# A change to a kernel

A Trainium2 kernel in raw Bass. Each change is traced through the code before it is run; then its result is given, and at the end why.

## The inputs

From the reference program:

~~~python
D_MODEL = 1024
BATCH = 1
SEQ = 256
DEPTH = 2
HEAD_DIM = 64
N_HEADS = D_MODEL // HEAD_DIM
ATTN_WIDTH = N_HEADS * HEAD_DIM
ATTN_SCALE = HEAD_DIM ** -0.5
N_MIXERS = 4
Q_BLOCK = 128
ROW_CHUNK = 128
REL_BUCKETS = 32
REL_MAX_DIST = 2048
DILATED_PAIRS = ((128, 1), (512, 4), (2048, 16))
SB_CLIP = 60.0
NSA_KV_HEADS = 4
NSA_GROUP = N_HEADS // NSA_KV_HEADS
NSA_KV_WIDTH = NSA_KV_HEADS * HEAD_DIM
NSA_CMP_LEN = 32
NSA_CMP_STRIDE = 16
NSA_CMP_HIDDEN = 256
NSA_SEL_BLOCK = 64
NSA_TOP_N = 16
NSA_WINDOW = 512
MOBA_BLOCK = 256
MOBA_TOP_K = 3
N_EXPERTS = 16
N_GROUPS = 4
EXPERTS_PER_GROUP = N_EXPERTS // N_GROUPS
MOE_TOP_K = 2
D_EXPERT = 256
MOE_BLOCK = 256
DEEPNORM_ALPHA = (2 * DEPTH) ** 0.25
DEEPNORM_BETA = (8 * DEPTH) ** -0.25
LN_EPS = 1e-5
NEG_INF = -1e30
FORCED_SCORE = 1e9
GROUP_HEADS = 4
GROUP_WIDTH = D_MODEL // N_GROUPS
HEAD_DIM_2 = GROUP_WIDTH // GROUP_HEADS
MIX_WIDTH = N_GROUPS * GROUP_WIDTH
CONV_WIDTH = 3
RWKV_DECAY_RANK = 64
RET_CHUNK = 128
def setup_inputs(seed=0):
    out = dict(first_inputs(seed))
    for name, value in second_inputs(seed + 1).items():
        if name != "x":
            out[name + "_2"] = value
    return out
def setup_inputs(seed=0):
    import zlib
    import numpy as np
    out = dict(_drawn_inputs(seed))
    spreads = {}
    factors = {'ffn1_norm_2': 3.624,
     'rwkv_w2_f_2': 8.0,
     'rwkv_w2_b_2': 8.0,
     'rwkv_a0_f_2': 4.785,
     'rwkv_a0_b_2': 4.973,
     'rwkv_a2_f_2': 4.368,
     'rwkv_a2_b_2': 4.38,
     'rwkv_k_k_2': 21.942,
     'rwkv_k_a_2': 5.891,
     'rwkv_lnx_g_2': 8.0,
     'rwkv_lnx_b_2': 30.454,
     'ret_gn_g_2': 7.527,
     'mla_q_a_norm_2': 8.0,
     'mla_kv_a_norm_2': 8.0,
     'ffn2_norm_2': 5.382,
     'final_norm_2': 8.29}
    for name, (base, spread) in spreads.items():
        noise = np.random.default_rng([zlib.crc32(name.encode()), seed]).standard_normal(out[name].shape)
        drawn = base * np.exp(spread * noise) if base else spread * noise
        out[name] = jnp.asarray(drawn.astype(out[name].dtype))
    for name, factor in factors.items():
        out[name] = (out[name] * factor).astype(out[name].dtype)
    return out
~~~

## The kernel

This version passes the check below. Parts that the changes do not touch are left out, as marked.

~~~python
from contextlib import ExitStack
import concourse.bass as bass
import numpy as np
from concourse import mybir
F32 = mybir.dt.float32
F32R = mybir.dt.float32r
I32 = mybir.dt.int32
U32 = mybir.dt.uint32
ALU = mybir.AluOpType
ACT = mybir.ActivationFunctionType
AX_X = mybir.AxisListType.X
P = 128
SEQ = 256
TILES = SEQ // P
D = 1024
KC = D // P
HD = 64
HEADS = 16
PAIRS = HEADS // 2
GROUPS = 3
# ... lines 21 to 23 left out
EXPERTS, EXPERT_FF = 16, 256
GROUP = 4
PARTS = 5
EUNIT = 2 * D
# ... lines 28 to 30 left out
UNIT = 3 * KC * P
SLOTS = 4
NEG = -1e30
SB_CLIP = 60.0
CH = 64
MIX_HEADS = 4
U_CHUNKS = 30
# ... lines 38 to 85 left out
    out["eps"] = np.tile(np.array([[1e-5, 1e-6, 64e-5, 1.0, 0.0]]), (P, 1))
# ... lines 87 to 102 left out
    out["before"] = np.tile(lower4.reshape(1, 16), (P, 1))
# ... lines 104 to 107 left out
K_IOTA, K_SEL, K_ROW, K_TRI, K_ONE, K_GRP, N_PLACE = 0, 640, 656, 661, 725, 789, 795
# ... lines 109 to 132 left out
        down = f["exp_w_down"][l].reshape(EXPERTS, 1, 2, P, D).transpose(0, 1, 3, 2, 4).reshape(EXPERTS, 1, P, EUNIT)
# ... lines 134 to 178 left out
        self.units = 0
    def take(self, n, parts=True):
        out = []
        self.units += n if parts else 0
        for _ in range(n):
            out.append((self.next, self.count[self.next]))
            self.count[self.next] += 1
            self.next = (self.next + 1) % SLOTS
        return out
# ... lines 188 to 190 left out
def build_kernel(nc, d, out):
    ctx = ExitStack()
    consts = constants()
    with ctx:
# ... lines 195 to 221 left out
        rowv = place("rowv", plan["rowv"], [P, 2, D])
        stat = place("stat", plan["stat"], [P, TILES, 16])
        lead = place("lead", plan["lead"], [P, TILES, 4])
        zero = place("zero", plan["zero"], [P, 512], mybir.dt.bfloat16)
        scratch = place("scratch", plan["scratch"], [P, 22016])
        psum = ctx.enter_context(nc.psum_tensor("psum", [P, 8, 512], F32))
        rel_dram = nc.dram_tensor("rel_dram", [HEADS, GROUPS * 3 * P], F32, kind="Internal").ap()
# ... lines 229 to 232 left out
        eps = {k: T["eps"][:, i:i + 1] for i, k in enumerate(("ln", "rms", "gn", "one", "zero"))}
        def carve(at, *shape):
            size = int(np.prod(shape))
            v = scratch[:, at:at + size]
            names = "abcd"[:len(shape)]
            if len(shape) == 1:
                return v
            return v.rearrange(f"p ({' '.join(names)}) -> p {' '.join(names)}",
                               **{n: s for n, s in zip(names[1:], shape[1:])})
        glu_c = carve(0, 2, 2, SEQ)
        glu_t = carve(1024, SLOTS, SEQ)
        glu_hi = place("glu_hi", plan["scratch"] + 2048, [P, SLOTS, SEQ], F32R)
        glu_lo = place("glu_lo", plan["scratch"] + 3072, [P, SLOTS, SEQ], F32R)
        hn = carve(4096, TILES, D)
        router_w = early[:, 2048:2176].rearrange("p (k e) -> p k e", k=KC)
        router_b = early[:, 2176:2192]
        router_s = place("router_s", plan["small"] + 2192, [P, KC * 32 + 96], F32R)
        xg_gap = plan["scratch"] - plan["xT_hi"]
        xg_size = xg_gap + PARTS * D
        xg = bass.AP(tensor=place("xg", plan["xT_hi"], [P, xg_size], F32R)[:].tensor, offset=0,
                     ap=[[xg_size, P], [xg_gap, 2], [1, PARTS * D]])
        xg = xg.rearrange("p w (c k n) -> p w c k n", c=PARTS, k=KC)
        yg = xg.rearrange("p w c k n -> p w c (k n)")
        places = place("places", plan["oT"] + D, [P, N_PLACE])
# ... lines 257 to 286 left out
        ring_free = [sem(f"ring_free{i}") for i in range(SLOTS)]
# ... lines 288 to 291 left out
        rowv_full, rowv_used = sem("rowv_full"), sem("rowv_used")
        acc_ready = sem("acc_ready")
        acc_used = sem("acc_used")
        var_ready, dev_ready = sem("var_ready"), sem("dev_ready")
        rows_ready = sem("rows_ready")
        turned, turned_used = sem("turned"), sem("turned_used")
        high_ready, low_ready = sem("high_ready"), sem("low_ready")
        o_high, o_low = sem("o_high"), sem("o_low")
# ... lines 300 to 312 left out
        ex_y_high, ex_y_low = sem("ex_y_high"), sem("ex_y_low")
# ... lines 314 to 322 left out
        acc = psum[:, 4:8, :].rearrange("p (t n) c -> p t (n c)", t=TILES)
        def load_units(sp, units, n, floats, first_waits=None):
# ... lines 325 to 351 left out
        DIL_V = GROUPS
        def load_dilated(sp):
# ... lines 354 to 356 left out
            with sp.Fori(1, PAIRS) as p:
                for u in (0, DIL_V, 1, 2):
                    if u == DIL_V:
                        sp.wait_ge(v_ready, p * TILES)
                        src = d["dil_v"][bass.ds(p, 1)]
                    else:
                        sp.wait_ge(qk_ready, p * GROUPS + (u + 1 - GROUPS))
                        src = d["dil_qk"].rearrange("a g p n -> (a g) p n")[bass.ds(p * GROUPS + u, 1)]
# ... lines 365 to 378 left out
        sync_ring, pe_ring, act_ring, dve_ring = Ring(), Ring(), Ring(), Ring()
# ... lines 380 to 383 left out
        def act_split(j, i=0, floats=UNIT):
            s = (act_ring.next + j) % SLOTS
            nc.scalar.wait_ge(ring_full[s], i * 16 + 16 * (act_ring.count[s] + j // SLOTS + 1))
            nc.scalar.copy(ring_hi[:, s, 0:floats], ring[:, s, 0:floats]).then_inc(high_ready, 1)
        def dve_split(j, i=0, floats=UNIT):
            s = (dve_ring.next + j) % SLOTS
            nc.vector.wait_ge(high_ready, i * SLOTS + (dve_ring.units + j + 1))
            nc.vector.tensor_tensor(ring_lo[:, s, 0:floats], ring[:, s, 0:floats],
                                    ring_hi[:, s, 0:floats].bitcast(F32), ALU.subtract).then_inc(low_ready, 1)
# ... lines 393 to 396 left out
        class Uses:
            def __init__(self):
# ... lines 399 to 451 stand in the diff
                     .then_inc(rows_ready, 1)
# ... lines 453 to 455 left out
            for side in range(2 if flip else 1):
                x_hi, x_lo = ((xT_hi, xT_lo), (xTr_hi, xTr_lo))[side]
                for b in range(4):
                    u.turned += 1
# ... lines 460 to 466 stand in the diff
                            last = v.scalar_tensor_tensor(out=lo, in0=src, scalar=gain[:, 2 * b + c:2 * b + c + 1],
                                                          in1=hi, op0=ALU.mult, op1=ALU.subtract)
# ... lines 469 to 480 stand in the diff
                    else:
                        nc.scalar.wait_ge(acc_used, 2 * u.acc + t + 1)
                    nc.scalar.activation(hn[:, t, :], x[:, t, :], ACT.Square, accum_out=lead[:, t, 0:1])
                    nc.scalar.drain()
                    nc.scalar.activation(lead[:, t, 2:3], lead[:, t, 0:1], ACT.Sqrt, bias=eps["rms"],
                                         scale=1.0 / D).then_inc(dev_ready, 1)
            if ln or rms:
                u.acc += 1
            for side in range((2 if flip else 1) if turn else 0):
                x_hi = (xT_hi, xTr_hi)[side]
                for b in range(4):
# ... lines 492 to 545 stand in the diff
            for u in units:
                s, turn = slots[u]
                nc.tensor.wait_ge(ring_full[s], 16 * (turn + 1))
                if first and u == units[0]:
                    nc.tensor.wait_ge(acc_used, 2 * pe_u.acc)
                for c in range(2):
                    k = 2 * u + c
                    if ready is not None:
                        nc.tensor.wait_ge(ready[c], value)
                    for t in range(TILES):
                        for n in range(2):
                            last = nc.tensor.matmul(
# ... lines 558 to 563 stand in the diff
              .then_inc(acc_ready, 1)
            pe_u.acc += 1
        def act_output(u, ready, value):
            nc.scalar.wait_ge(ready, value)
            nc.scalar.copy(xT_hi[:, 2 * u:2 * u + 2, :], oT[:, 2 * u:2 * u + 2, :]).then_inc(o_high, 1)
            act_u.o += 1
        def dve_output(u):
            dve_u.o += 1
            nc.vector.wait_ge(o_high, dve_u.o)
            nc.vector.tensor_tensor(xT_lo[:, 2 * u:2 * u + 2, :], oT[:, 2 * u:2 * u + 2, :],
                                    xT_hi[:, 2 * u:2 * u + 2, :].bitcast(F32), ALU.subtract).then_inc(o_low, 1)
        glu_done = {"pe": 0, "act": 0, "dve": 0}
        def steps(engine, n, body):
# ... lines 577 to 580 left out
            for j in range(rest):
# ... lines 582 to 592 stand in the diff
                                         xT_both[:, :, k, :], start=(k == 0), stop=False)
# ... lines 594 to 600 stand in the diff
                    tok = slice(t * P, (t + 1) * P)
                    for h in range(2):
# ... lines 603 to 609 stand in the diff
                down(i, j)
            if pe_u.acc:
# ... lines 612 to 625 stand in the diff
            def silu(i, j):
                b = j % 2
                nc.scalar.wait_ge(gate_up, i * SLOTS + (base + j + 1))
                nc.scalar.copy(glu_c[:, b, :, :], psum[:, 2 * b:2 * b + 2, SEQ:2 * SEQ]).then_inc(cross_copied, 1)
# ... lines 630 to 643 left out
        def dve_glu(chunks, more=True):
# ... lines 645 to 659 left out
            def step(i, j):
                hidden(i, j)
                dve_split(j + 2, i)
            steps(v, chunks - 2, step)
            hidden(0, chunks - 2)
            dve_ring.take(chunks)
# ... lines 666 to 673 stand in the diff
            **{n: s for n, s in zip("bcd"[:len(shape) - 1], shape[1:])}) if len(shape) > 1 else rt[:, at:at + shape[0]]
# ... lines 675 to 704 left out
        Y_ORDER = (2, 3, 4, 0, 1)
# ... lines 706 to 713 left out
        def load_experts(sp, l):
# ... lines 715 to 718 left out
            for e, u in SPLIT_ORDER:
# ... lines 720 to 722 left out
                src = d["moe_w"][l, :, j, u][bass.ds(group[g], 1)].rearrange("o p n -> (o p) n")
                sp.dma_start(ring_flat[:, unit_cols_of(e, u)], src).then_inc(unit_full(e, u), 16)
# ... lines 725 to 731 left out
        def ex_act_split(l, e, u):
            loaded = act_ring.count[e % 2 * 2 + u] if u < 2 else N_EX // 2 * l
            nc.scalar.wait_ge(unit_full(e, u), 16 * (loaded + e // 2 + 1))
            nc.scalar.copy(high_flat[:, unit_cols_of(e, u)], ring_flat[:, unit_cols_of(e, u)]).then_inc(high_ready, 1)
        def ex_dve_split(l, e, u):
            cols = unit_cols_of(e, u)
            nc.vector.wait_ge(high_ready, dve_ring.units + SPLIT_AT[e, u] + 1)
            nc.vector.tensor_tensor(low_flat[:, cols], ring_flat[:, cols], high_flat[:, cols].bitcast(F32),
                                    ALU.subtract).then_inc(low_ready, 1)
        def split_router():
# ... lines 742 to 747 left out
            v.tensor_tensor(cols[:, :, 1, :], router_w, cols[:, :, 0, :].bitcast(F32), ALU.subtract)\
             .then_inc(router_split, 1)
        def pool_places(l):
            nc.gpsimd.wait_ge(o_low, 4 * (l + 1))
            nc.gpsimd.dma_start(places[:], d["places"]).then_inc(places_loaded, 16)
# ... lines 753 to 760 stand in the diff
            last.then_inc(logits_raw, 1)
# ... lines 762 to 769 left out
            tri, one = bf(K_TRI), bf(K_ONE)
# ... lines 771 to 774 left out
            pe.matmul(psum[:, 1, 72:76], one, g_hot[:, 1, :], start=False, stop=True).then_inc(group_counts, 1)
# ... lines 776 to 882 left out
        def pe_experts(l):
            pe = nc.tensor
            def gates(i):
                c, e, j = STEPS[i]
                for k in range(KC):
                    u = k // (KC // 2)
                    if k % (KC // 2) == 0:
                        pe.wait_ge(low_ready, pe_ring.units + SPLIT_AT[e, u] + 1)
                    at = unit_cols_of(e, u).start + k % (KC // 2) * 512
                    last = products(psum[:, 6, :], xg[:, 0, c, k, :], xg[:, 1, c, k, :],
                                    high_flat[:, at:at + 512], low_flat[:, at:at + 512],
                                    start=(k == 0), stop=(k == KC - 1))
                last.then_inc(ex_gates, 1)
# ... lines 896 to 900 left out
            def down(i):
                c, e, j = STEPS[i]
                pe.wait_ge(low_ready, pe_ring.units + SPLIT_AT[e, 2] + 1)
                pe.wait_ge(ex_t_low, N_STEPS * l + i + 1)
                if i == 0:
                    pe.wait_ge(picked_copied, 2 * KC * (l + 1))
                if j == 0 and c > 2:
                    pe.wait_ge(ex_y_low, PARTS * l + c - 2)
                for n in range(2):
                    for h in range(2):
                        at = unit_cols_of(e, 2).start + n * D + h * 512
                        last = products(psum[:, Y_BANK[c] + h, :], ht_hi[:, n, :], ht_lo[:, n, :],
                                        high_flat[:, at:at + 512], low_flat[:, at:at + 512],
                                        start=(j == 0 and n == 0), stop=(j == GROUP - 1 and n == 1))
                last.then_inc(ex_down, 1)
# ... lines 916 to 924 left out
            gates(0)
            pick_singles()
            turn_hidden(0)
            for i in range(1, N_STEPS):
                gates(i)
                down(i - 1)
# ... lines 931 to 946 stand in the diff
            return i == 0 or STEPS[i - 1][1] != STEPS[i][1]
        def is_pair(e):
            return EXPERT_ORDER[e][0] == 0
        def act_experts(l):
            act = nc.scalar
            def take_picked(k):
                act.wait_ge(picked, 2 * KC * l + k + 1)
                if k < KC:
                    src = psum[:, (0, 2, 3, 4, 5)[k % 5], :].rearrange("p (w c n) -> p w c n", w=2, c=2)
                    act.copy(xg[:, :, 0:2, k, :], src).then_inc(picked_copied, 1)
                else:
                    n = 2 * ((k - KC) % 3)
                    src = psum[:, n:n + 2, 0:3 * P].rearrange("p w (c n) -> p w c n", c=3)
                    act.copy(xg[:, :, 2:5, k - KC, :], src).then_inc(picked_copied, 1)
# ... lines 961 to 963 left out
            def high(i):
                act.wait_ge(ex_turned, N_STEPS * l + i + 1)
                act.copy(ht_hi[:].rearrange("p c n -> p (c n)"), psum[:, 7, 0:SEQ]).then_inc(ex_t_high, 1)
# ... lines 967 to 998 left out
        def dve_experts(l):
# ... lines 1000 to 1009 left out
            def take_y(i):
                c, e, j = STEPS[i]
                if j == GROUP - 1:
                    v.wait_ge(ex_y_high, PARTS * l + Y_ORDER.index(c) + 1)
                    v.tensor_tensor(yg[:, 1, c, :].rearrange("p (h n) -> p h n", h=2), psum[:, Y_BANK[c]:Y_BANK[c] + 2, :],
                                    yg[:, 0, c, :].bitcast(F32).rearrange("p (h n) -> p h n", h=2), ALU.subtract)\
                     .then_inc(ex_y_low, 1)
# ... lines 1017 to 1027 left out
            for i in range(1, N_STEPS):
# ... lines 1029 to 1043 left out
                if i == N_STEPS - 1:
                    experts_done(dve_ring)
# ... lines 1046 to 1052 stand in the diff
            nc.tensor.wait_ge(early_loaded, 32)
            nc.tensor.wait_ge(zero_ready, 1)
            for g in range(GROUPS):
                last = nc.tensor.matmul(psum[0:HEADS, 4 + g, 0:3 * P], rel_tab[0:BUCKETS + 1, :],
                                        hot[0:BUCKETS + 1, g * 3 * P:(g + 1) * 3 * P], start=True, stop=True)
# ... lines 1058 to 1069 stand in the diff
                                        start=(k == 0), stop=(k == KC - 1))
                last.then_inc(qk_ready, 1)
            def project_v(p, t):
                if t == 0:
                    pe.wait_ge(low_ready, SLOTS * p + (unit_turn(DIL_V) + 1))
                if not (isinstance(p, int) and p == 0 and t == 0):
                    pe.wait_ge(v_copied, TILES * p + t)
                for k in range(KC):
                    tok, cols = slice(t * P, (t + 1) * P), slice(k * GROUPS * P, (k + 1) * GROUPS * P)
# ... lines 1079 to 1082 left out
            def scores(p, u, par):
# ... lines 1084 to 1088 left out
                for g in range(GROUPS):
                    dst = psum[:, 4, g * P:(g + 1) * P] if t == 0 else psum[:, 2 + g // 2, g % 2 * SEQ:(g % 2 + 1) * SEQ]
# ... lines 1091 to 1116 left out
            def body(p, par, more):
                qk = lambda g: more and project_qk(p + 1, g)
                vv = lambda t: more and project_v(p + 1, t)
                scores(p, 0, par); scores(p, 1, par); qk(0)
                turn_probs(p, 0, par); scores(p, 2, par); vv(0)
# ... lines 1122 to 1129 stand in the diff
            project_qk(0, 1)
            project_qk(0, 2)
# ... lines 1132 to 1151 left out
        def dve_dilated():
# ... lines 1153 to 1157 left out
            def biased_max(p, u, par):
# ... lines 1159 to 1163 left out
                if t == 0:
                    src = psum[:, 4, 0:3 * P].rearrange("p (g c) -> p g c", g=GROUPS)
                    bias = bias_sb[:, par, a, :].rearrange("p (g c) -> p g c", g=GROUPS)[:, :, P:SEQ]
# ... lines 1167 to 1274 left out
        def pool_rows(n, rows=2):
            if n:
                nc.gpsimd.wait_ge(rowv_used, n)
            nc.gpsimd.dma_start(rowv[:, 0:rows, :], d["row_vectors"][2 * n:2 * n + rows].partition_broadcast(P))\
                .then_inc(rowv_full, 16)
        def pool_bias():
            pool = nc.gpsimd
            pool.wait_ge(rel_stored, 16)
            def load(p, par):
                for a in range(2):
                    src = bass.AP(tensor=rel_dram.tensor, offset=p * (2 * GROUPS * 3 * P) + a * GROUPS * 3 * P,
# ... lines 1286 to 1294 left out
        def pe_sticks():
            pe = nc.tensor
            units = pe_ring.units
            slots = pe_ring.take(PAIRS)[:SLOTS]
            def project_qk(p):
                s, _ = slots[p % SLOTS]
                pe.wait_ge(low_ready, units + p + 1)
                if not (isinstance(p, int) and p == 0):
# ... lines 1303 to 1308 stand in the diff
                                        start=(k == 0), stop=(k == KC - 1))
                last.then_inc(qk_ready, 1)
            def project_v(p):
                s, _ = slots[p % SLOTS]
                if not (isinstance(p, int) and p == 0):
                    pe.wait_ge(v_copied, TILES * PAIRS + p)
                for t in range(TILES):
                    for k in range(KC):
                        tok, cols = slice(t * P, (t + 1) * P), slice(k * 384 + 2 * P, k * 384 + 3 * P)
# ... lines 1318 to 1321 left out
            def scores(p, a):
# ... lines 1323 to 1328 left out
                first = pe.matmul(psum[:, 2 + a, 0:P], q[:, 0:P], k[:, P:SEQ], start=True, stop=True)
                if a == 0:
                    first.then_inc(ring_free[slots[p % SLOTS][0]], 1)
# ... lines 1332 to 1337 left out
            def weigh(p, a):
                par = p % 2
                if a == 0:
                    pe.wait_ge(v_copied, TILES * PAIRS + p + 1)
                    if not isinstance(p, int) or p:
                        pe.wait_ge(o_copied, PAIRS + p)
                pe.wait_ge(probsT_copied, 4 * PAIRS + p * 2 + (a + 1))
                for t, blocks in enumerate((((0, 1),), ((1, 0), (2, 1)))):
                    for n, (b, kt) in enumerate(blocks):
                        last = pe.matmul(psum[a * HD:(a + 1) * HD, 7, t * P:(t + 1) * P],
                                         sb_v[:, par, kt * P + a * HD:kt * P + (a + 1) * HD],
# ... lines 1349 to 1355 stand in the diff
            project_qk(1)
# ... lines 1357 to 1366 left out
        def dve_sticks():
# ... lines 1368 to 1383 left out
            def suffix(p, a):
# ... lines 1385 to 1393 left out
                v.tensor_tensor(sb_p[:, a, :], sb_z[:, a, :], sb_r[:, a, :], ALU.subtract).then_inc(sb_minus, 1)
# ... lines 1395 to 1398 left out
            def chain(p, low=None):
                clip(p, 0); clip(p, 1)
                if low is not None:
                    split(low)
# ... lines 1403 to 1408 stand in the diff
            for p in range(PAIRS):
# ... lines 1410 to 1422 left out
        def act_sticks():
            act = nc.scalar
            def take_qk(p, par):
                act.wait_ge(qk_ready, GROUPS * PAIRS + p + 1)
                act.copy(sb_qk[:, par, :], psum[:, 0, :]).then_inc(qk_copied, 1)
# ... lines 1428 to 1569 left out
        def pe_inputs(l):
            pe = nc.tensor
            def body(i, units, first, slots):
                for u in range(units):
                    s, turn = slots[u]
                    pe.wait_ge(low_ready, 4 * i + (base + first // 3 + u + 1))
                    for c in range(3):
                        m = 3 * u + c
                        if first + m >= 28:
                            continue
# ... lines 1580 to 1585 stand in the diff
                        last.then_inc(u_ready, 1)
                    pe.matmul(psum[0:1, 4, 0:1], zero[:, 0:1], zero[:, 0:1], start=True, stop=True)\
                      .then_inc(ring_free[s], 1)
                n = min(3 * units, 28 - first)
                pe.wait_ge(u_copied_v, 6 * i + 14 * l + (first + n) // 2)
                pe.wait_ge(u_copied_a, 6 * i + 14 * l + (first + n) // 2)
            base = pe_ring.units
            slots = pe_ring.take(U_CHUNKS // 3)
# ... lines 1594 to 1596 left out
        def take_inputs(engine, copy, odd, copied, split, l):
            def body(i, n, first):
                for m in range(odd, n, 2):
                    engine.wait_ge(u_ready, 12 * i + 28 * l + first + m + 1)
                    dst = uT[:, first + m, :] if isinstance(i, int) else \
                        uT[:, bass.ds(i * 12 + m, 1), :].rearrange("p o n -> p (o n)")
                    copy(dst, psum[:, m % 4, 0:SEQ]).then_inc(copied, 1)
# ... lines 1604 to 1714 left out
        ML_SCALE = 96 ** -0.5
# ... lines 1716 to 2010 left out
        def dve_rwkv(l):
# ... lines 2012 to 2128 left out
            v.scalar_tensor_tensor(out=flat(rw_y), in0=psum[:, 5, :], scalar=-1.0 / HD, in1=flat(rw_y),
                                   op0=ALU.mult, op1=ALU.add).then_inc(rw_cent, 1)
# ... lines 2131 to 2144 left out
        def sync_second_block(sp):
# ... lines 2146 to 2151 left out
            sp.dma_start(out[0].rearrange("(t p) n -> p t n", p=P), hn).then_inc(stored, 16)
            sp.wait_ge(stored, 16)
        def pool_second_block():
# ... lines 2155 to 2161 left out
            pool.wait_ge(rw_done, DEPTH)
            pool.dma_start(rowv[:, 0:1, :], d["row_vectors"][8:9].partition_broadcast(P)).then_inc(rowv_full, 16)
# ... lines 2164 to 2186 stand in the diff
                dve_retention(l)
                dve_latent(l)
                dve_rwkv(l)
                dve_ring.take(4, parts=False)
                dve_split(0)
                dve_norm(1.0, rms=True, gain=col(l, V_F2, KC))
                dve_split(1)
# ... lines 2194 to 2199 stand in the diff
                last = nc.vector.tensor_tensor(hn[:, t, :], hn[:, t, :], rowv[:, 0, :], ALU.mult)
            last.then_inc(final_ready, 1)
        def act_second_block():
            act_rope_tables()
            for l in range(DEPTH):
                act_glu(FF_CHUNKS)
                act_norm(rms=True, gain=col(l, V_MIX, KC))
# ... lines 2207 to 2222 left out
        def _(sp):
# ... lines 2224 to 2233 left out
        def _(pool):
# ... lines 2235 to 2252 left out
        def _(pe):
            pe.wait_ge(x_loaded, 16)
            pe.wait_ge(ident_loaded, 16)
            pe_turn(x, counted=False)
# ... lines 2257 to 2273 stand in the diff
            v.memset(zero[:], 0.0)
            v.memset(rel_tab[BUCKETS:BUCKETS + 1, :], NEG).then_inc(zero_ready, 1)
            dve_norm(None)
            dve_dilated()
            dve_norm("norm", ln=True)
# ... lines 2279 to 2288 left out
        def _(act):
# ... lines 2290 to 2314 left out
~~~

## The check

Each version is built for the chip and then run in the instruction-level simulator with its race detector on. The run must end, and the outputs must be finite and agree with the reference within bounds. A version can fail by a data race, a semaphore race, a deadlock, NaN or inf, wrong values, a read of memory that it has not written, or a refusal by the build. The simulator fills memory that was never written with NaN and refuses most reads of bytes that still belong to an earlier tile. The race detector takes semaphore waits and drains, with what follows from them, as order. Queue order serves between TensorE's matmuls and transposes, except in the row-tile case below; on another engine it does not order a compute instruction's write after an earlier compute instruction's read, whatever the distance. It also counts as data races, when nothing orders them, two engines on one PSUM bank and 32-partition quadrant, reads included; two matmuls from different row tiles of one tiling mode into one bank and quadrant; and two Pool instructions in which different Q7 cores both read or both write the same 16 partitions, the cores being counted from each operand's start partition. A wait on an engine's compute instruction covers its earlier compute instructions. Most reads of SBUF or PSUM bytes last written under another tensor's name are refused, padding included.

## Change 1, to the kernel above

~~~diff
--- before.py
+++ after.py
@@ -399,53 +399,51 @@
                 self.acc = self.var = self.dev = self.rows = self.turned = self.rowv = self.o = 0
         pe_u, dve_u, act_u = Uses(), Uses(), Uses()
         def dve_add():
-            nc.vector.wait_ge(acc_ready, dve_u.acc + 1)
+            nc.vector.wait_ge(acc_ready, TILES * (dve_u.acc + 1))
             dve_u.acc += 1
             for t in range(TILES):
                 nc.vector.tensor_tensor(x[:, t, :], x[:, t, :], acc[:, t, :], ALU.add).then_inc(acc_used, 1)
         def dve_norm(update, ln=False, rms=False, gain=None, turn=True, flip=False):
             u, v = dve_u, nc.vector
-            if update is not None:
-                v.wait_ge(acc_ready, u.acc + 1)
-                u.acc += 1
-                for t in range(TILES):
+            for t in range(TILES):
+                if update is not None:
+                    v.wait_ge(acc_ready, TILES * u.acc + t + 1)
                     if update == "norm":
                         v.scalar_tensor_tensor(out=x[:, t, :], in0=x[:, t, :], scalar=ALPHA, in1=acc[:, t, :],
                                                op0=ALU.mult, op1=ALU.add).then_inc(acc_used, 1)
                     else:
                         v.scalar_tensor_tensor(out=x[:, t, :], in0=acc[:, t, :], scalar=update, in1=x[:, t, :],
                                                op0=ALU.mult, op1=ALU.add).then_inc(acc_used, 1)
+                if not ln:
+                    continue
+                v.drain()
+                for h in range(2):
+                    v.bn_stats(stat[:, t, 6 * h:6 * h + 6], x[:, t, 512 * h:512 * h + 512])
+                v.drain()
+                v.bn_aggr(lead[:, t, 0:2], stat[:, t, 0:12]).then_inc(var_ready, 1)
+                v.wait_ge(rowv_full, 16 * (u.rowv + 1))
+                v.drain()
+                v.scalar_tensor_tensor(out=x[:, t, :], in0=x[:, t, :], scalar=lead[:, t, 0:1],
+                                       in1=rowv[:, 0, :], op0=ALU.subtract, op1=ALU.mult)
+                v.wait_ge(dev_ready, u.dev + (2 if rms else 1) * t + 1)
+                v.reciprocal(lead[:, t, 3:4], lead[:, t, 2:3])
+                v.drain()
+                v.scalar_tensor_tensor(out=x[:, t, :], in0=x[:, t, :], scalar=lead[:, t, 3:4],
+                                       in1=rowv[:, 1, :], op0=ALU.mult, op1=ALU.add)\
+                 .then_inc(var_ready if rms else rows_ready, 1)
+            if update is not None:
+                u.acc += 1
                 v.drain()
             if ln:
-                for t in range(TILES):
-                    for h in range(2):
-                        v.bn_stats(stat[:, t, 6 * h:6 * h + 6], x[:, t, 512 * h:512 * h + 512])
-                v.drain()
-                for t in range(TILES):
-                    last = v.bn_aggr(lead[:, t, 0:2], stat[:, t, 0:12])
-                last.then_inc(var_ready, 1)
-                v.wait_ge(rowv_full, 16 * (u.rowv + 1))
                 u.rowv += 1
-                v.drain()
-                for t in range(TILES):
-                    v.scalar_tensor_tensor(out=x[:, t, :], in0=x[:, t, :], scalar=lead[:, t, 0:1],
-                                           in1=rowv[:, 0, :], op0=ALU.subtract, op1=ALU.mult)
-                v.wait_ge(dev_ready, u.dev + 1)
-                u.dev += 1
-                v.reciprocal(lead[:, :, 3:4], lead[:, :, 2:3])
-                v.drain()
-                for t in range(TILES):
-                    v.scalar_tensor_tensor(out=x[:, t, :], in0=x[:, t, :], scalar=lead[:, t, 3:4],
-                                           in1=rowv[:, 1, :], op0=ALU.mult, op1=ALU.add)\
-                     .then_inc(var_ready if rms else rows_ready, 1)
-                v.drain()
+                u.dev += 0 if rms else TILES
                 v.sem_inc(rowv_used, 1)
             rows = x
             if rms:
                 rows = hn
                 for t in range(TILES):
-                    v.wait_ge(dev_ready, u.dev + 1)
-                    u.dev += 1
+                    u.dev += 2 if ln else 1
+                    v.wait_ge(dev_ready, u.dev)
                     v.reciprocal(lead[:, t, 3:4], lead[:, t, 2:3])
                     v.drain()
                     v.tensor_scalar(hn[:, t, :], x[:, t, :], lead[:, t, 3:4], None, ALU.mult)\
@@ -460,7 +458,7 @@
                     v.wait_ge(turned_high, u.turned)
                     for c in range(2):
                         lo, hi = x_lo[:, 2 * b + c, :], x_hi[:, 2 * b + c, :].bitcast(F32)
-                        src = psum[:, b, c * SEQ:(c + 1) * SEQ]
+                        src = psum[:, 4 * side + b, c * SEQ:(c + 1) * SEQ]
                         if gain is None:
                             last = v.tensor_tensor(lo, src, hi, ALU.subtract)
                         else:
@@ -469,12 +467,15 @@
                     last.then_inc(turned_used, 1)
         def act_norm(ln=False, rms=False, gain=None, turn=True, flip=False):
             u = act_u
-            if ln:
-                nc.scalar.wait_ge(var_ready, u.var + 1)
-                u.var += 1
-                nc.scalar.activation(lead[:, :, 2:3], lead[:, :, 1:2], ACT.Sqrt, bias=eps["ln"]).then_inc(dev_ready, 1)
-            if rms:
-                for t in range(TILES):
+            if ln or rms:
+                nc.scalar.activation(stat[:, 0, 13:14], eps["one"], ACT.Sqrt)
+            for t in range(TILES):
+                if ln:
+                    nc.scalar.wait_ge(var_ready, u.var + 1)
+                    u.var += 1
+                    nc.scalar.activation(lead[:, t, 2:3], lead[:, t, 1:2], ACT.Sqrt, bias=eps["ln"])\
+                        .then_inc(dev_ready, 1)
+                if rms:
                     if ln:
                         nc.scalar.wait_ge(var_ready, u.var + 1)
                         u.var += 1
@@ -492,54 +493,66 @@
                     u.turned += 1
                     nc.scalar.wait_ge(turned, u.turned)
                     if gain is None:
-                        last = nc.scalar.copy(x_hi[:, 2 * b:2 * b + 2, :].rearrange("p c n -> p (c n)"), psum[:, b, :])
+                        last = nc.scalar.copy(x_hi[:, 2 * b:2 * b + 2, :].rearrange("p c n -> p (c n)"),
+                                              psum[:, 4 * side + b, :])
                     else:
                         for c in range(2):
-                            last = nc.scalar.activation(x_hi[:, 2 * b + c, :], psum[:, b, c * SEQ:(c + 1) * SEQ],
+                            last = nc.scalar.activation(x_hi[:, 2 * b + c, :],
+                                                        psum[:, 4 * side + b, c * SEQ:(c + 1) * SEQ],
                                                         ACT.Copy, scale=gain[:, 2 * b + c:2 * b + c + 1])
                     last.then_inc(turned_high, 1)
         def pe_warm(n, bank):
             for _ in range(n):
                 nc.tensor.matmul(psum[:, bank, :], zero[:, 0:P], zero[:, 0:512], start=True, stop=True)
-        def pe_turn(rows, flip=False, counted=True, warm=0):
+        def pe_turn(rows, flip=False, counted=True, warm=(0, 0)):
             u = pe_u
-            pe_warm(warm, 0)
-            for side in range(2 if flip else 1):
-                for t in range(TILES):
-                    if counted and side == 0:
-                        u.rows += 1
-                        nc.tensor.wait_ge(rows_ready, u.rows)
+            pe_warm(warm[0], 0)
+            for t in range(TILES):
+                if t:
+                    pe_warm(warm[1], 4)
+                if counted:
+                    u.rows += 1
+                    nc.tensor.wait_ge(rows_ready, u.rows)
+                for side in range(2 if flip else 1):
+                    if side and t == 0:
+                        nc.tensor.wait_ge(acc_used, 2 * u.acc)
                     for b in range(4):
-                        if side and t == 0:
-                            nc.tensor.wait_ge(turned_used, u.turned - 3 + b)
                         for c in range(2):
                             src = rows[:, t, (2 * b + c) * P:(2 * b + c + 1) * P]
-                            dst = psum[:, b, c * SEQ + t * P:c * SEQ + (t + 1) * P]
                             if side:
-                                dst = psum[:, b, c * SEQ + (1 - t) * P:c * SEQ + (2 - t) * P]
+                                dst = psum[:, 4 + b, c * SEQ + (1 - t) * P:c * SEQ + (2 - t) * P]
                                 last = nc.tensor.matmul(dst, src, T["flip"], start=True, stop=True)
                             else:
+                                dst = psum[:, b, c * SEQ + t * P:c * SEQ + (t + 1) * P]
                                 last = nc.tensor.transpose(dst, src, T["ident"])
                         if t == TILES - 1:
                             last.then_inc(turned, 1)
-                u.turned += 4
+            u.turned += 8 if flip else 4
+        def rows_turned(k, sides_left=0):
+            if k % 2 == 0:
+                nc.tensor.wait_ge(turned_used, pe_u.turned - 4 * sides_left - 3 + k // 2)
         def pe_project(ready, value):
             nc.tensor.wait_ge(ready, value)
-            for u, (s, _) in enumerate(pe_ring.take(4)):
-                nc.tensor.wait_ge(low_ready, pe_ring.units - 3 + u)
-                nc.tensor.wait_ge(o_low, pe_u.o + u + 1)
-                if u == 0 and pe_u.acc:
-                    nc.tensor.wait_ge(acc_used, 2 * pe_u.acc)
-                for c in range(2):
-                    k = 2 * u + c
-                    for t in range(TILES):
-                        tok = slice(t * P, (t + 1) * P)
+            slots = pe_ring.take(4)
+            for t in range(TILES):
+                tok = slice(t * P, (t + 1) * P)
+                for u, (s, _) in enumerate(slots):
+                    if t == 0:
+                        nc.tensor.wait_ge(low_ready, pe_ring.units - 3 + u)
+                        nc.tensor.wait_ge(o_low, pe_u.o + u + 1)
+                        if u == 0 and pe_u.acc:
+                            nc.tensor.wait_ge(acc_used, 2 * pe_u.acc)
+                    for c in range(2):
+                        k = 2 * u + c
                         for n in range(2):
                             cols = slice(c * D + n * 512, c * D + (n + 1) * 512)
                             last = products(psum[:, 4 + 2 * t + n, :], xT_hi[:, k, tok], xT_lo[:, k, tok],
                                             ring_hi[:, s, cols], ring_lo[:, s, cols],
                                             start=(k == 0), stop=(k == KC - 1))
-                last.then_inc(ring_free[s], 1)
+                    if t == TILES - 1:
+                        last.then_inc(ring_free[s], 1)
+                if t == 0:
+                    last.then_inc(acc_ready, 1)
             pe_u.o += 4
             end_project()
         def pe_project_some(slots, units, first=True, last_units=True, ready=None, value=0):
@@ -558,6 +571,8 @@
                                 psum[:, 4 + 2 * t + n, :], oT[:, k, t * P:(t + 1) * P],
                                 ring[:, s, c * D + n * 512:c * D + (n + 1) * 512],
                                 start=(first and k == 2 * units[0]), stop=(last_units and k == 2 * units[-1] + 1))
+                        if last_units and k == 2 * units[-1] + 1 and t == 0:
+                            last.then_inc(acc_ready, 1)
                 last.then_inc(ring_free[s], 1)
         def end_project(bank=0):
             nc.tensor.matmul(psum[0:1, bank, 0:1], zero[:, 0:1], zero[:, 0:1], start=True, stop=True)\
@@ -582,11 +597,13 @@
                 body(0, turns * SLOTS + j)
         def pe_glu(chunks):
             base, s0, units = glu_done["pe"], pe_ring.next, pe_ring.units
-            def gates(i, j):
+            def gates(i, j, fresh=False):
                 s = (s0 + j) % SLOTS
                 nc.tensor.wait_ge(low_ready, i * SLOTS + (units + j + 1))
                 for part in range(2):
                     for k in range(KC):
+                        if fresh and part == 0:
+                            rows_turned(k)
                         cols = slice(part * D + k * P, part * D + (k + 1) * P)
                         bank = 2 * (j % 2) + part
                         nc.tensor.matmul(psum[:, bank, :].rearrange("p (w n) -> p w n", w=2), ring_hi[:, s, cols],
@@ -594,7 +611,7 @@
                         last = nc.tensor.matmul(psum[:, bank, 0:SEQ], ring_lo[:, s, cols], xT_hi[:, k, :],
                                                 start=False, stop=(k == KC - 1))
                 last.then_inc(gate_up, 1)
-            def down(i, j):
+            def down(i, j, final=False):
                 s = (s0 + j) % SLOTS
                 nc.tensor.wait_ge(hidden_ready, i * SLOTS + (base + j + 1))
                 for t in range(TILES):
@@ -603,7 +620,9 @@
                         cols = slice(2 * D + h * 512, 2 * D + (h + 1) * 512)
                         last = products(psum[:, 4 + 2 * t + h, :], glu_hi[:, j % SLOTS, tok], glu_lo[:, j % SLOTS, tok],
                                         ring_hi[:, s, cols], ring_lo[:, s, cols],
-                                        start=False, stop=False, skip_group_check=True)
+                                        start=False, stop=final, skip_group_check=True)
+                    if final and t == 0:
+                        last.then_inc(acc_ready, 1)
                 last.then_inc(ring_free[s], 1)
             def step(i, j):
                 gates(i, j + 1)
@@ -612,14 +631,11 @@
                 nc.tensor.wait_ge(acc_used, 2 * pe_u.acc)
             for b in range(4):
                 nc.tensor.matmul(psum[:, 4 + b, :], zero[:, 0:P], zero[:, 0:512], start=True, stop=False)
-            gates(0, 0)
+            gates(0, 0, fresh=True)
             steps(nc.tensor, chunks - 1, step)
-            down(0, chunks - 1)
-            for b in range(4):
-                last = nc.tensor.matmul(psum[:, 4 + b, :], zero[:, 0:P], zero[:, 0:512], start=False, stop=True)
-            last.then_inc(acc_ready, 1)
+            down(0, chunks - 1, final=True)
+            end_project()
             pe_ring.take(chunks)
-            pe_u.acc += 1
             glu_done["pe"] += chunks
         def act_glu(chunks, more=True):
             base = glu_done["act"]
@@ -666,8 +682,6 @@
             if more:
                 dve_split(0)
             hidden(0, chunks - 1)
-            if more:
-                dve_split(1)
             glu_done["dve"] += chunks
         R = lambda at, *shape: rt[:, at:at + int(np.prod(shape))].rearrange(
             "p (" + " ".join("abcd"[:len(shape)]) + ") -> p " + " ".join("abcd"[:len(shape)]),
@@ -753,8 +767,8 @@
         def pe_router(l):
             pe = nc.tensor
             pe.wait_ge(router_split, 1)
-            pe.wait_ge(turned_used, pe_u.turned)
             for k in range(KC):
+                rows_turned(k)
                 for half in (xT_hi, xT_lo):
                     last = pe.matmul(psum[:, 0, 0:SEQ], router_s[:, k * 32:k * 32 + P], half[:, k, :],
                                      start=(k == 0 and half is xT_hi), stop=(k == KC - 1 and half is xT_lo))
@@ -931,16 +945,17 @@
                 turn_hidden(i)
             down(N_STEPS - 1)
             pe.wait_ge(acc_used, 2 * pe_u.acc)
-            for parts in (Y_ORDER[:-1], Y_ORDER[-1:]):
-                pe.wait_ge(ex_y_low, PARTS * l + (PARTS if parts[0] == Y_ORDER[-1] else PARTS - 1))
-                for t in range(TILES):
+            for t in range(TILES):
+                for parts in (Y_ORDER[:-1], Y_ORDER[-1:]):
+                    if t == 0:
+                        pe.wait_ge(ex_y_low, PARTS * l + (PARTS if parts[0] == Y_ORDER[-1] else PARTS - 1))
                     for h in range(2):
                         for c in parts:
                             for w in range(2):
                                 last = pe.matmul(psum[:, 4 + 2 * t + h, :], gather_s[:, c, t * P:(t + 1) * P],
                                                  yg[:, w, c, h * 512:(h + 1) * 512],
                                                  start=(c == Y_ORDER[0] and w == 0), stop=(c == Y_ORDER[-1] and w == 1))
-            last.then_inc(acc_ready, 1)
+                last.then_inc(acc_ready, 1)
             pe_u.acc += 1
             experts_done(pe_ring)
         def first_of(i):
@@ -1046,7 +1061,6 @@
                     dve_split(0)
             low(N_STEPS - 1)
             take_y(N_STEPS - 1)
-            dve_split(1)
         def width(t):
             return P * (t + 1)
         def pe_rel_bias():
@@ -1058,12 +1072,14 @@
             last.then_inc(rel_ready, 1)
         def pe_dilated():
             pe = nc.tensor
-            def project_qk(p, g):
+            def project_qk(p, g, fresh=False):
                 pe.wait_ge(low_ready, SLOTS * p + (unit_turn(g) + 1))
                 if not (isinstance(p, int) and p == 0 and g == 0):
                     pe.wait_ge(qk_copied, 3 * p + g)
                 for part in range(2):
                     for k in range(KC):
+                        if fresh and part == 0:
+                            rows_turned(k)
                         cols = slice(k * SEQ + part * P, k * SEQ + (part + 1) * P)
                         last = products(psum[:, 0, part * SEQ:(part + 1) * SEQ], unit_hi(g)[:, cols],
                                         ring_lo[:, g, cols], xT_hi[:, k, :], xT_lo[:, k, :],
@@ -1122,8 +1138,7 @@
                 weigh(p, 0, par); turn_probs(p, 1, par); vv(1)
                 scores(p, 3, par); weigh(p, 1, par); turn_probs(p, 2, par); qk(1)
                 weigh(p, 2, par); turn_probs(p, 3, par); qk(2); weigh(p, 3, par)
-            pe.wait_ge(turned_used, pe_u.turned)
-            project_qk(0, 0)
+            project_qk(0, 0, fresh=True)
             pe_rel_bias()
             project_v(0, 0)
             project_v(0, 1)
@@ -1303,6 +1318,8 @@
                     pe.wait_ge(qk_copied, GROUPS * PAIRS + p)
                 for part, (hi, lo) in enumerate(((xT_hi, xT_lo), (xTr_hi, xTr_lo))):
                     for k in range(KC):
+                        if isinstance(p, int) and p == 0:
+                            rows_turned(k, 1 - part)
                         cols = slice(k * 384 + part * P, k * 384 + (part + 1) * P)
                         last = products(psum[:, 0, part * SEQ:(part + 1) * SEQ], ring_hi[:, s, cols],
                                         ring_lo[:, s, cols], hi[:, k, :], lo[:, k, :],
@@ -1349,7 +1366,6 @@
                                          sb_aT[:, a, b * P:(b + 1) * P], start=(n == 0), stop=(n == len(blocks) - 1))
                 if a == 1:
                     last.then_inc(o_ready, 1)
-            pe.wait_ge(turned_used, pe_u.turned)
             project_qk(0)
             project_v(0)
             scores(0, 0); scores(0, 1)
@@ -1403,6 +1419,7 @@
                 suffix(p, 0); suffix(p, 1); strict(p, 0); strict(p, 1)
             def split(u):
                 dve_split(u, floats=UNIT if u < PAIRS else 2 * D)
+            dve_split(1)
             take_v(0, 0)
             chain(0, 2)
             take_v(1, 1)
@@ -1580,6 +1597,8 @@
                         if m >= 4:
                             pe.wait_ge((u_copied_v, u_copied_a)[m % 2], 6 * i + 14 * l + (first + m - 4) // 2 + 1)
                         for k in range(KC):
+                            if first + m == 0:
+                                rows_turned(k)
                             cols = slice(k * 384 + c * P, k * 384 + (c + 1) * P)
                             last = products(psum[:, m % 4, 0:SEQ], ring_hi[:, s, cols], ring_lo[:, s, cols],
                                             xT_hi[:, k, :], xT_lo[:, k, :], start=(k == 0), stop=(k == KC - 1))
@@ -2164,23 +2183,22 @@
         def pe_second_block():
             for l in range(DEPTH):
                 pe_glu(FF_CHUNKS)
-                pe_turn(hn, warm=20)
-                nc.tensor.wait_ge(turned_used, pe_u.turned)
+                pe_turn(hn, warm=(10, 2))
                 pe_inputs(l)
                 pe_retention(l)
                 pe_latent(l)
                 pe_rwkv(l)
-                pe_turn(hn, warm=20)
-                nc.tensor.wait_ge(turned_used, pe_u.turned)
+                pe_turn(hn, warm=(16, 2))
                 pe_glu(FF_CHUNKS)
                 if l < DEPTH - 1:
-                    pe_turn(hn, warm=20)
-                    nc.tensor.wait_ge(turned_used, pe_u.turned)
+                    pe_turn(hn, warm=(10, 2))
         def dve_second_block():
+            dve_split(1)
             dve_rope_tables()
             for l in range(DEPTH):
                 dve_glu(FF_CHUNKS)
                 dve_norm(0.5, rms=True, gain=col(l, V_MIX, KC))
+                dve_split(1)
                 take_inputs(nc.vector, nc.vector.tensor_copy, 0, u_copied_v, dve_split, l)
                 dve_ring.take(U_CHUNKS // 3)
                 dve_conv(l)
@@ -2194,6 +2212,7 @@
                 dve_glu(FF_CHUNKS, l < DEPTH - 1)
                 if l < DEPTH - 1:
                     dve_norm(0.5, rms=True, gain=col(l + 1, V_F1, KC))
+                    dve_split(1)
             dve_norm(0.5, rms=True, turn=False)
             nc.vector.wait_ge(rowv_full, 16 * 5)
             for t in range(TILES):
@@ -2257,17 +2276,16 @@
             pe_dilated()
             pe.wait_ge(tables_loaded, 16)
             pe_project(o_copied, PAIRS)
-            pe_turn(x, warm=36)
+            pe_turn(x, warm=(0, 18))
             pe_router(0)
             pe_experts(0)
-            pe_turn(x, flip=True, warm=36)
+            pe_turn(x, flip=True, warm=(4, 0))
             pe_sticks()
             pe_project(o_copied, PAIRS + PAIRS)
-            pe_turn(x, warm=36)
+            pe_turn(x, warm=(0, 18))
             pe_router(1)
             pe_experts(1)
-            pe_turn(hn, warm=44)
-            nc.tensor.wait_ge(turned_used, pe_u.turned)
+            pe_turn(hn, warm=(30, 2))
             pe_second_block()
         @block.vector
         def _(v):
~~~

### Trace

1. Hunks in order.
- `dve_add`/`dve_norm`: `acc_ready` counts two per accumulation; update, `bn_stats`, `bn_aggr` and normalise run per tile t; `dev_ready`/`var_ready` counts change.
- DVE turn read: bank `4 * side + b`.
- `act_norm`: dummy Sqrt into `stat[:, 0, 13:14]`, per-tile Sqrt, flip side in banks 4-7.
- `pe_turn`: t outside side, warm pair (banks 0 and 4), flip waits on `acc_used`; new `rows_turned`.
- `pe_project`, `pe_project_some`, `pe_glu`, `pe_experts`: `acc_ready` also after t=0.
- `dve_split(1)` leaves `dve_glu` and `dve_experts` for places after the norms.
- Router, dilated, sticks, inputs: whole `turned_used` waits become `rows_turned(k)`.

2. `acc_ready` counts. `pe_project` increments at t=0 and again in `end_project`: 2. `pe_glu`: `down(..., final=True)` increments at t=0, `end_project()` gives the second and does `pe_u.acc += 1`, which replaces the removed line. `pe_experts` increments once per t. `pe_project_some` adds one at k = `2 * units[-1] + 1`, t=0, and a later `end_project` supplies the other. DVE waits 2a+1, then 2a+2; `dve_add` waits 2(a+1). Consistent.

3. `end_project()` in `pe_glu` writes bank 0, partition 0. Can ACT or DVE still read a gate there? The final `down` waited on `hidden_ready` for the last chunk, which follows the readers of the gates on both engines. No conflict.

4. `stop=final` replaces four zero matmuls. Banks 4-7 were opened by zero matmuls with `start=True`; every down has `start=False`. The last data matmul now carries the `stop` for each bank, and the t=0 increment covers banks 4 and 5. DVE reads 4 and 5 while PE writes 6 and 7.

5. Counts with ln and rms both on. DVE t=0 waits dev+1, t=1 waits dev+3; the later loop waits dev+2 and dev+4. ACT increments in the order ln t0, rms t0, ln t1, rms t1: 1, 2, 3, 4. `var_ready` comes twice per tile, and ACT consumes two per tile. For ln alone, dev advances by TILES = 2. No cycle: DVE t=1 needs ACT's third increment, and ACT gets there after DVE's second `var_ready` of tile 0.

6. `pe_turn`. Warm matmuls into bank 4 before t=1 follow `rows_ready` of tile 0, which on DVE comes after its read of `acc[:, 0]`. The flip writes banks 4-7 after `acc_used` reaches 2*acc, so both tiles have been read. `turned` is incremented at t=1 for side 0 b=0..3, then side 1 b=0..3, the order ACT and DVE consume; total 8, as `u.turned += 8`.

7. `rows_turned(k)`. k=0 waits turned-3, k=2 turned-2, k=6 turned. Each covers chunks 2b and 2b+1 of both halves. Bank 0 is first written after b=0 is consumed; `gates` writes bank 1 (part 1) only after k=6, when all four are consumed. `pe_inputs` m=0 writes bank 0, and bank 1 comes after its k=6. Sticks part 0 waits turned-7 to turned-4, part 1 turned-3 to turned, before scores or weigh touch banks 2, 3 and 7.

8. Moved `dve_split(1)`. `dve_glu` does its `take(chunks)` before the removed line, and no take lies between there and the new call, so slot and count are the same. The first PE consumer needs only split 0 (`units + 1`); split 1 follows the norm and needs nothing from PE beyond the turns. `dve_sticks` issues it before `chain(0, 2)`, keeping the `low_ready` order. No hang.

9. Which memory did the single late `acc_ready` protect? It told DVE that all gather matmuls had finished, reads included. In `pe_experts` the gather reads `yg[:, w, c, h * 512:(h + 1) * 512]` for every c in 0..4, both w, for t=0 and again for t=1. `yg` is `xg`: w=1 starts at `xg_gap` after `plan["xT_hi"]`, that is `plan["scratch"]`, and runs PARTS*D = 5120 floats. So `yg[:, 1, 4, :]` is scratch floats 4096..5119.

10. `hn = carve(4096, TILES, D)` is scratch 4096..6143, and `hn[:, 0, :]` is 4096..5119. It is the same memory as `yg[:, 1, 4, :]`.

11. Who writes `hn[:, 0, :]` after experts? PE runs `pe_experts(1)` and then `pe_turn(hn, warm=(30, 2))`, so this norm has rms. The DVE and ACT calls for it are left out; the `var_ready if rms` branch inside `if ln` serves an ln+rms norm, and no printed norm call has both flags. Follow that form:
- PE ends the t=0 gather (banks 4, 5): `acc_ready` = 2a+1.
- DVE t=0: wait 2a+1 passes; update, stats, `var_ready`.
- ACT: Sqrt, `dev_ready`. DVE normalises tile 0, second `var_ready`.
- ACT: `nc.scalar.activation(hn[:, t, :], x[:, t, :], ACT.Square, ...)` at t=0 writes scratch 4096..5119.
- PE t=1: 2 h x 5 c x 2 w = 20 matmuls, four of which read `yg` with c=4 (two of them w=1). Nothing in the chain waits for them.
With rms alone, ACT would wait `acc_used` 2a+1, also a tile-0 event, so the gap is the same either way.

12. Does another line order it? ACT's remaining waits before the Square are on `var_ready`, whose source is DVE's tile 0, whose source is `acc_ready` 2a+1. `ex_y_low` orders the writers of `yg` before the gather, not the gather's t=1 reads before ACT. The engines are independent and order across them comes only from semaphores, as the Trainium skill's "Trainium Architecture — The Big Picture" states. Previously the increment sat on the last gather matmul, so every read preceded the Square. Now ACT's write and PE's t=1 read are unordered.

13. Other norms. After `pe_experts(0)` the turned rows are x, which does not overlap `yg`; xT writes wait for `rows_ready` of tile 1, after the second `acc_ready`. After `pe_glu` the t=1 down reads `glu_hi`/`glu_lo`, scratch 2048..4095, below `hn`. `pe_project` reads xT, untouched by the tile-0 norm.

14. Weighing: semaphore counts and the order of accesses to the PSUM banks hold, and no hang appears. The fault found is ACT's Square into `hn[:, 0, :]` over `yg[:, 1, 4, :]`, which the second tile's gather after `pe_experts(1)` still reads. The missing order holds on every schedule, whether or not values are spoiled. The forecast is a data race in SBUF reported by the detector.

Verdict before the run: it fails with a data race (chance of passing: 6 in 100).

### Result

The version failed with a data race.

~~~text
RaceCondition: Single-core race (core 0)
WRITE(scratch_64) without proper synchronization with prior op READ(xg_68) which is PE instruction #4957, but this WRITE is only synchronized with PE instructions through #4951.
Prior Instruction I-6323 :  PE Matmult out=[dt.float32@psum_set+3072:[[4096, 128], [1, 512]]] in=[dt.float32r@xg_68_set+27712:[[28736, 128], [1, 512]], dt.float32r@gather_s_74_set+1152:[[1280, 128], [1, 128]]] start_tensor_calc=False stop_tensor_calc=False tile_size=(128, 128) tile_position=(0, 0) 
Current Instruction I-14074 : ACT Activation wait:S[var_ready]>=8 out=[dt.float32@scratch_64_set+4096:[[22016, 128], [1, 1024]], dt.float32@lead_62_set:[[8, 128], [1, 1]]] in=[dt.float32@x_rows_49_set:[[2048, 128], [1, 1024]], 0, 1, 0] func=ActivationFunctionType.Square 
~~~

## Why change 1 failed

Another version passed the same check. Against the failing version:

~~~diff
--- before.py
+++ after.py
@@ -244,6 +244,7 @@
         glu_hi = place("glu_hi", plan["scratch"] + 2048, [P, SLOTS, SEQ], F32R)
         glu_lo = place("glu_lo", plan["scratch"] + 3072, [P, SLOTS, SEQ], F32R)
         hn = carve(4096, TILES, D)
+        squares = carve(20480, D)
         router_w = early[:, 2048:2176].rearrange("p (k e) -> p k e", k=KC)
         router_b = early[:, 2176:2192]
         router_s = place("router_s", plan["small"] + 2192, [P, KC * 32 + 96], F32R)
@@ -481,7 +482,8 @@
                         u.var += 1
                     else:
                         nc.scalar.wait_ge(acc_used, 2 * u.acc + t + 1)
-                    nc.scalar.activation(hn[:, t, :], x[:, t, :], ACT.Square, accum_out=lead[:, t, 0:1])
+                    nc.scalar.activation(squares if ln else hn[:, t, :], x[:, t, :], ACT.Square,
+                                         accum_out=lead[:, t, 0:1])
                     nc.scalar.drain()
                     nc.scalar.activation(lead[:, t, 2:3], lead[:, t, 0:1], ACT.Sqrt, bias=eps["rms"],
                                          scale=1.0 / D).then_inc(dev_ready, 1)
@@ -620,7 +622,7 @@
                         cols = slice(2 * D + h * 512, 2 * D + (h + 1) * 512)
                         last = products(psum[:, 4 + 2 * t + h, :], glu_hi[:, j % SLOTS, tok], glu_lo[:, j % SLOTS, tok],
                                         ring_hi[:, s, cols], ring_lo[:, s, cols],
-                                        start=False, stop=final, skip_group_check=True)
+                                        start=False, stop=final, skip_group_check=not final)
                     if final and t == 0:
                         last.then_inc(acc_ready, 1)
                 last.then_inc(ring_free[s], 1)
~~~

`pe_experts` now puts `last.then_inc(acc_ready, 1)` inside `for t in range(TILES)`, so DVE may start tile 0 while PE still gathers tile 1.

The message's numbers fit. The `xg` row is 28736 floats, so `xg_gap` is 28736 - 5120 = 23616, and offset 27712 is w=1, float 4096: `yg[:, 1, 4, 0:512]`. Offset 1152 in `gather_s` (c=4, second 128) is t=1. If #4951 is the last t=0 matmul, #4957 is the sixth of t=1 (c=2, 3, 4, both w, h=0).

Through DVE's tile 0, ACT passes `var_ready` >= 8 and issues `ACT.Square` into `hn[:, 0, :]`, scratch 4096..5119. The deciding rule, from the check and the message: a cross-engine write after a read needs an order derived from semaphores. In the passing kernel the sole `acc_ready` sat on the last gather matmul.

The repair's `squares = carve(20480, D)` covers floats 20480..21503, outside yg's 0..5119, and `squares if ln else hn[:, t, :]` sends the Square there. That cures it: DVE's own `hn` write comes after its tile-1 wait on `acc_ready`.

The Trainium skill's "Trainium Architecture — The Big Picture" calls unsynced access a real hazard. A chip could gather overwritten values; whether timing would hide it was not run.

The trace in hindsight. Steps 9 to 12 decided it: the single late `acc_ready` had also guarded the gather's reads of `yg[:, 1, 4, :]`, which shares scratch 4096..5119 with `hn[:, 0, :]`. The message names that pair, with t=1, c=4, w=1.

Step 11 rested on a left-out call and assumed ln with rms. The awaited `var_ready` value 8 fits: three ln norms give 6, then two increments for tile 0. The repair's `if ln` agrees.

The pass of the other version, which keeps the other per-tile handoffs, agrees with steps 2 to 8 and 13 on counts, banks and moved splits, in the simulator only. That version also sets `skip_group_check=not final` in `down`, which has no part in the reported race, so its pass does not test step 4's closing matmul exactly as the failing version wrote it. The trace named no second fault.

To carry over. When a completion increment is split per tile so that a consumer starts earlier, list every buffer the remaining producer instructions still read, and check by address whether the released chain writes any of them, discarded outputs such as a Square kept only for its `accum_out` included.
